# A change to a kernel

A Trainium2 kernel in raw Bass. Each change is traced through the code before it is run; then its result is given, and at the end why.

## The inputs

From the reference program:

~~~python
D_MODEL = 1024
BATCH = 1
SEQ = 256
DEPTH = 1
HEAD_DIM = 64
BRANCH_WIDTH = D_MODEL // 2
N_BRANCHES = 4
N_HEADS = BRANCH_WIDTH // HEAD_DIM
SSM_HEADS = N_HEADS
SSM_GROUPS = 2
SSM_STATE = 128
SSM_CONV = 4
SSM_CHUNK = 256
SSM_BC = SSM_GROUPS * SSM_STATE
SSM_CONV_DIM = BRANCH_WIDTH + 2 * SSM_BC
MOBA_BLOCK = 256
MOBA_TOPK = 3
MOBA_Q_CHUNK = 64
FOX_Q_BLOCK = 128
SWA_WINDOW = 128
SWA_KV_HEADS = 2
REL_BUCKETS = 32
REL_MAX_EXACT = REL_BUCKETS // 2
REL_MAX_DISTANCE = 1024
N_BIAS_HEADS = 2 * N_HEADS
D_FF = 256 * math.ceil(8 * D_MODEL / 3 / 256)
NORM_EPS = 1e-6
SPLIT_SIZES = (
    BRANCH_WIDTH,
    SSM_CONV_DIM,
    SSM_HEADS,
    3 * BRANCH_WIDTH,
    3 * BRANCH_WIDTH,
    N_HEADS,
    BRANCH_WIDTH,
    2 * SWA_KV_HEADS * HEAD_DIM,
    N_BRANCHES * D_MODEL,
)
D_IN_PROJ = sum(SPLIT_SIZES)
SPLIT_POINTS = [int(v) for v in np.cumsum(SPLIT_SIZES)[:-1]]
CHUNK = 64
Q_BLOCK = 128
N_MIX_HEADS = D_MODEL // HEAD_DIM
RWKV_DECAY_LORA = 64
def setup_inputs(seed=0):
    out = dict(first_inputs(seed))
    for name, value in second_inputs(seed + 1).items():
        if name != "x":
            out[name + "_2"] = value
    return out
def setup_inputs(seed=0):
    import zlib
    import numpy as np
    out = dict(_drawn_inputs(seed))
    spreads = {}
    factors = {'conv_b': 3.3,
     'sinks': 2.795,
     'rwkv_w2_2': 6.622,
     'rwkv_a0_2': 4.159,
     'rwkv_k_k_2': 118.866,
     'rwkv_k_a_2': 3.15,
     'rwkv_gn_g_2': 15.496,
     'rwkv_gn_b_2': 39.949,
     'mla_q_norm_g_2': 8.0,
     'mla_kv_norm_g_2': 8.0,
     'mla_q_qk_g_2': 8.0,
     'mla_k_qk_g_2': 8.0,
     'gdn_o_norm_g_2': 13.124,
     'ln_ffn_g_2': 3.564,
     'rwkv_r_k_2': 4.069}
    for name, (base, spread) in spreads.items():
        noise = np.random.default_rng([zlib.crc32(name.encode()), seed]).standard_normal(out[name].shape)
        drawn = base * np.exp(spread * noise) if base else spread * noise
        out[name] = jnp.asarray(drawn.astype(out[name].dtype))
    for name, factor in factors.items():
        out[name] = (out[name] * factor).astype(out[name].dtype)
    return out
~~~

## The kernel

This version passes the check below. Parts that the changes do not touch are left out, as marked.

~~~python
from contextlib import ExitStack
import concourse.bass as bass
from concourse import mybir
F32 = mybir.dt.float32
F32R = mybir.dt.float32r
I32 = mybir.dt.int32
ALU = mybir.AluOpType
ACT = mybir.ActivationFunctionType
AX_X = mybir.AxisListType.X
P = 128
S = 256
TT = S // P
D = 1024
KD = D // P
HD = 64
NH = 8
BW = 512
EPS = 1e-6
# ... lines 19 to 23 left out
RH = 6
MH, QK, NOPE, ROPE = 4, 96, 64, 32
NM = 2 * RH
LEVELS = 7
# ... lines 28 to 84 left out
E_HALF = 0.6065306597126334
# ... lines 86 to 88 left out
TOKEN_CHUNKS = [("in1", 5), ("in1", 9), ("in1", 10), ("out1", 0), ("out1", 1), ("out2", 0), ("out2", 1)]
# ... lines 90 to 93 left out
def ring(names, banks, start=0):
    return [(name, banks[(start + k) % len(banks)]) for k, name in enumerate(names)]
HIGH = [4, 5, 6, 7]
ALL8 = [4, 5, 6, 7, 0, 1, 2, 3]
FILLS = norm_fills(0) + [(("table",), 4)]
FILLS += [(("dt_T",), 5), (("xs_T", 0), 6), (("xs_T", 1), 7), (("cb", 0), 4), (("cb", 1), 5)]
FILLS += [(("y_T", 0, b), JOB_AT["gate", 6, b] % 4) for b in range(2)]
# ... lines 101 to 108 stand in the diff
def matrix(c, h):
    n = c * 3 + h // 2
    return 4 * (n // 2) + 2 * (h % 2) + n % 2
PLACES = sorted((matrix(c, h), c, h) for c in range(2) for h in range(RH))
BETWEEN = {("rw", 1): [("av", 0), ("av", 1)], ("rw", 2): [("gq_r", 0), ("gq_r", 1)], ("rw", 3): [("gk_r", 0), ("gk_r", 1)],
# ... lines 114 to 139 left out
def build(nc, x, weights, params, params2, consts, tables, rel_bias, norm_final, positions, table_dram, out):
    with ExitStack() as ctx:
# ... lines 142 to 144 left out
        def sem(name):
            if name not in sems:
                sems[name] = ctx.enter_context(nc.semaphore(name))
            return sems[name]
# ... lines 149 to 155 left out
        RING_LOW = [over(f"RING_LOW{i}", f"weights{i}", 0, [SLOT]) for i in range(NRING)]
        X = sb("X", [P, TT, D])
        HN = placed("HN", [P, TT, D])
# ... lines 159 to 161 left out
        NF = sb("NF", [P, D])
# ... lines 163 to 165 left out
        STAT = sb("STAT", [P, 64])
        SM8 = placed("SM8", [P, 1792])
        DECAY_PARTS = over("DECAY_PARTS", "SM8", 1280, [512])
# ... lines 169 to 172 left out
        ARENA = placed("ARENA", [P, 26112])
        OVER_HT, OVER_HN = over("OVER_HT", "HT", 0, [KD, S]), over("OVER_HN", "HN", 0, [KD, S])
        FIRST_HIGH, FIRST_LOW = over("FIRST_HIGH", "BIAS", 0, [KD, S]), over("FIRST_LOW", "BIAS", KD * S, [KD, S])
# ... lines 176 to 201 left out
        def prm2(name, j=0, n=1):
            a = P2COL[name][0] + j
            return P2[:, a:a + n]
# ... lines 205 to 215 left out
        ones = cst("ones")
# ... lines 217 to 238 left out
        RZ = area(0, 11, S)
        LO, K3, V3, R3 = RZ[:, 0:2, :], RZ[:, 2:5, :], RZ[:, 5:8, :], RZ[:, 8:11, :]
        A3, KK, GM, BON, GG, LW, G3, E3, T3 = [area(2816 + 768 * i, 3, S) for i in range(9)]
# ... lines 242 to 261 left out
        KROWS, NROWS = HN[0:HD, 1, 768:896], HN[0:HD, 1, 896:1024]
        LATE_ROWS, HEADS = NF[:, 512:896], NF[:, 896:992]
# ... lines 264 to 266 left out
        CQF, SQM = area(15872, 3, S), area(16640, 3, S)
        KR = area(17408, TT, ROPE)
        QM, KM = area(17472, 8, QK), area(18240, 8, QK)
        VM = area(19008, TT, MH * HD)
        SQQ = area(19520, 8, QK)
        QTm, KTm = area(20288, MH, S), area(21312, MH, S)
        COS, SIN, ROT = area(22336, TT, 16), area(22368, TT, 16), area(19520, 4, 128)
# ... lines 274 to 281 left out
        def fill_arrived(eng, name):
            eng.wait_ge(sem("fills_written"), FILL_AT[name] + 1)
            return bank_of(name)
        def fill_out(ins, name):
            ins.then_inc(sem(f"fill_out{FILLS[FILL_AT[name]][1]}"), 1)
        def wait_fill_out(eng, name):
            f = FILL_AT[name]
            eng.wait_ge(sem(f"fill_out{FILLS[f][1]}"), FILL_USES[f] + 1)
        def job_arrived(eng, job):
            eng.wait_ge(sem("jobs_written"), JOB_AT[job] + 1)
            return job_bank(job)
        def job_out(ins, job):
            ins.then_inc(sem(f"job_out{JOB_AT[job] % 4}"), 1)
        def wait_job_out(eng, job):
            j = JOB_AT[job]
            eng.wait_ge(sem(f"job_out{j % 4}"), j // 4 + 1)
        def piece_parts(k):
            kind, i, _ = PIECES[k]
            rows = 4 if (kind, i) in TOKEN_CHUNKS else {"branch": 4, "down1": 2, "down2": 2}.get(kind, KD)
# ... lines 301 to 307 left out
        def piece_source(k):
            kind, i, j = PIECES[k]
            width = CHUNKS[CHUNK_AT[kind, i]][2]
            rows = {"branch": 4, "down1": width // D, "down2": width // D}.get(kind, KD)
# ... lines 312 to 332 left out
        def gate_parts(p):
# ... lines 334 to 336 left out
            low = RING_LOW[slot][:, cut].rearrange("p (k n) -> p k n", k=2)
# ... lines 338 to 384 left out
        SUMSQ, MEANSQ, RMS, RSTD = [STAT[:, 2 * i:2 * i + 2] for i in range(4)]
        HALF_SUMS = STAT[:, 54:62].rearrange("p (q t c) -> p q t c", q=2, t=TT)
        TWO_SUMS, TWO_SCALES = [STAT[:, a:a + 4].rearrange("p (t q) -> p t q", t=TT) for a in (0, 4)]
        SPARE = STAT[:, 62:63]
        JUNK = {1: area(0, 4, 512), 4: area(8192, 4, 512)}
        JUNK2 = [area(9728, 512)] + [SM8[:, 512 * i:512 * (i + 1)] for i in range(2)]
        TOKEN_NORMS = {0: 0, 1: 1, 2: 2, 4: 3}
# ... lines 392 to 397 stand in the diff
        QKSS = area(22500, 16)
        POSF = area(22516, 2)
        SPX, DECAY, ACUM, FCUM, SPT = [SM8[0:NH, a:b] for a, b in ((0, 512), (512, 768), (768, 1024), (1024, 1280), (1280, 1792))]
        BETA, GCUM, EGCUM, EKEND, GAX, GSPT, GLOG = [SM8[0:RH, a:b] for a, b in (
            (0, 256), (256, 512), (512, 768), (768, 896), (1024, 1280), (1280, 1536), (1536, 1792))]
        @block.tensor
        def _(pe):
            state = {"fill": 0, "job": 0, "operand": None}
            def wait_operand(k):
                if state["operand"] is not None:
                    if k % 2 == 0:
                        wait_fill_out(pe, (*state["operand"], k // 2))
                    if k == KD - 1:
                        state["operand"] = None
            def open_fill(name):
                f = state["fill"]
                assert FILLS[f][0] == name, (FILLS[f], name)
                b = FILLS[f][1]
                if FILL_USES[f]:
                    pe.wait_ge(sem(f"fill_out{b}"), FILL_USES[f])
                return BK[b]
# ... lines 419 to 424 left out
            def close_fill(ins):
                state["fill"] += 1
                ins.then_inc(sem("fills_written"), 1)
            def open_job(job):
                j = state["job"]
                assert JOBS[j] == job, (JOBS[j], job)
                if j >= 4:
                    pe.wait_ge(sem(f"job_out{j % 4}"), j // 4)
                return BK[j % 4]
            def close_job(ins):
                state["job"] += 1
                ins.then_inc(sem("jobs_written"), 1)
            def chunk(kind, i, k, n):
                slot, turn = weight_slots(kind, i)
                pe.wait_ge(sem(f"weights_in{slot}"), 16 * turn)
                return rings[slot][:, 0:k * n].rearrange("p (k n) -> p k n", k=k)
            def product_f(o, w, a, n=P):
                for k in range(KD):
                    wait_operand(k)
                    ins = pe.matmul(o, w[:, k, a:a + n], HT[:, k, :], start=(k == 0), stop=(k == KD - 1))
                return ins
# ... lines 446 to 462 left out
            def split_piece(kind, i, j):
                k = PIECE_AT[kind, i, j]
                pe.wait_ge(sem("pieces_split"), k + 1)
                return piece_parts(k)
            def product3(o, left, right, first=True, last=True, at=0):
                n = len(left[0])
                for k in range(n):
                    wait_operand(at + k)
                    for a, b in ((0, 0), (0, 1), (1, 0)):
# ... lines 472 to 486 stand in the diff
                for t in range(2):
                    ins = product_f(o[:, t * S:(t + 1) * S], w, (2 * j + t) * P)
                close_job(ins)
            def t_half(kind, i, j, high, low, ready=None):
                w = split_piece(kind, i, j)
                for tt in range(TT):
                    if j == 0:
                        o = open_job((kind, i, tt))
# ... lines 495 to 519 left out
            for n, low in enumerate(("first_low_by_pool", "first_low_by_dve")):
                pe.wait_ge(sem(low), 1)
# ... lines 522 to 709 left out
            def down(kind, high, low, nk, ready, fills):
                o = [bank_of((fills, b)) for b in range(4)]
                for b in range(4):
                    f = FILL_AT[fills, b]
                    pe.wait_ge(sem(f"fill_out{FILLS[f][1]}"), FILL_USES[f])
                def part(c, k, b):
# ... lines 716 to 749 left out
            stream2 = (IN2_HIGH, IN2_LOW)
            w = split_piece("in2", 0, 0)
            o = open_job(("in2", 0, 0))
            for t in range(2):
                ins = product3(o[:, t * S:(t + 1) * S], [[part[:, k, t * P:(t + 1) * P] for k in range(KD)] for part in w],
                               [[part[:, k, :] for k in range(KD)] for part in stream2])
            close_job(ins)
            w = split_piece("in2", 0, 1)
            o = open_job(("in2", 0, 1))
            product3(o[:, 0:S], [[part[:, k, 0:P] for k in range(KD)] for part in w],
                     [[part[:, k, :] for k in range(KD)] for part in stream2])
            for tt in range(TT):
                ins = product3(o[:, S + tt * ROPE:S + (tt + 1) * ROPE],
# ... lines 763 to 769 stand in the diff
                    for n, t in enumerate(tiles):
                        yield o[:, n * S:(n + 1) * S], t, t == tiles[-1]
            def head_sums(names, src, ready, count):
                pe.wait_ge(sem(ready), count)
                for o, t, last in tile_slots(names):
# ... lines 775 to 786 stand in the diff
            for n, tiles in enumerate(((0, 1), (2,))):
                banks = open_halves(("lora", 2 * n), ("lora", 2 * n + 1))
                for j, t in enumerate(tiles):
                    for pb, o in zip((0, HD), banks):
                        ins = pe.matmul(o[:, j * S:(j + 1) * S], prm2("w2a2", t * P, P)[pb:pb + HD, :],
# ... lines 792 to 818 stand in the diff
                        ins = pe.matmul(o[32 * c:32 * c + 32, :], HEADS[:, 32 * t:32 * t + 32], src[:, t, c * P:(c + 1) * P],
                                        start=(t == 0), stop=(t == 2))
                return ins
            pe.wait_ge(sem("rw_squares"), 1)
            pe.wait_ge(sem("heads_by_pool"), 1)
            pe.wait_ge(sem("selectors_by_act"), 1)
            close_fill(row_sums(open_fill(("kk_ss",))[:, 0:P], T3))
            close_job(product_f(open_job(("in2", 3, 1))[:, 0:S], w, 2 * P))
            o = open_job(("in2", 3, 2))
            for k in range(KD):
                for t, pb in enumerate((0, 32)):
                    ins = pe.matmul(o[pb:pb + RH, 0:S], w[:, k, 384 + RH * t:384 + RH * (t + 1)], HT[:, k, :],
# ... lines 831 to 869 left out
            pe.wait_ge(sem("heads_done"), NP + MH)
# ... lines 871 to 939 left out
            def pair_rows(t):
# ... lines 941 to 980 left out
            def decays():
                pe.wait_ge(sem("gdn_parts"), 1)
                for g in range(3):
                    o = open_fill(("decay", g))
                    for n in range(4):
                        m, c, h = PLACES[4 * g + n]
                        rows = DECAY_PARTS[:, c * P:(c + 1) * P]
# ... lines 988 to 1046 left out
            def delta_after(lv):
# ... lines 1048 to 1054 left out
                elif lv == 3:
# ... lines 1056 to 1065 left out
                    pe.wait_ge(sem("rw_squares"), 3)
# ... lines 1067 to 1076 left out
            def inverse(fam, part, after=None):
# ... lines 1078 to 1095 left out
                for g in range(3):
                    wait_fill_out(pe, (fam, "t", LEVELS - 2, g))
# ... lines 1098 to 1103 left out
                for g in range(3):
                    wait_fill_out(pe, (fam, "p", LEVELS - 1, g))
# ... lines 1106 to 1111 left out
            def wait_inverse(fam):
                for g in range(3):
                    wait_fill_out(pe, (fam, "tt", LEVELS - 1, g))
# ... lines 1115 to 1126 left out
            for b in range(4):
                pe.wait_ge(sem(f"fill_out{b}"), sum(bank == b for _, bank in FILLS))
# ... lines 1129 to 1198 left out
        def _(act):
# ... lines 1200 to 1206 left out
            def root(n, src, dst, ready, done):
                act.wait_ge(sem(ready), n)
                act.activation(dst, src, ACT.Sqrt).then_inc(sem(done), 1)
            def warm_root():
                act.activation(SPARE, SMALL[0], ACT.Sqrt)
# ... lines 1212 to 1239 left out
            def scale_second(m):
                act.wait_ge(sem("token_scales"), 2 * TOKEN_NORMS[m] + 2)
                src, scale = (HN, TWO_SCALES[:, 1, 1:2]) if m == 2 else (X, RSTD[:, 1:2])
                act.activation(HN[:, 1, 512:D], src[:, 1, 512:D], ACT.Copy, scale=scale).then_inc(sem("hn1_second"), 1)
            def split_high(k):
                if k >= len(PIECES):
                    return
                kind, i, _ = PIECES[k]
                slot, turn = weight_slots(kind, i)
                act.wait_ge(sem(f"weights_in{slot}"), 16 * turn)
                if PIECES[k] == ("in2", 0, 0):
                    act.wait_ge(sem("hidden_split"), FF1_CHUNKS)
                elif PIECES[k] == ("in2", 0, 1):
                    fill_arrived(act, ("down1", 3))
                elif PIECES[k][0:2] in (("down1", 5), ("down2", 7)):
                    wait_piece_used(act, k - (3 if PIECES[k] in OWN_PARTS else 2))
                elif k >= 2 and kind != "out2":
                    wait_piece_used(act, k - 2)
                act.activation(piece_parts(k)[0], piece_source(k), ACT.Copy).then_inc(sem("pieces_high"), 1)
            def norm_gains(n):
                gain = [prm("norm_mix", 0, 8), prm("norm_ffn", 0, 8), prm("ln_mix", 0, 8), prm("ln_ffn", 0, 8)][n]
                high = (FIRST_HIGH, OVER_HT, IN2_HIGH, OVER_HT)[n]
# ... lines 1262 to 1276 left out
            def gate_high(p):
# ... lines 1278 to 1283 left out
                high, _, src = gate_parts(p)
                act.activation(high, src, ACT.Copy).then_inc(sem("gate_high"), 1)
            def conv_tap(n, release=True):
                job, half, _ = conv_tile(n)
                w, bias = conv_weights(n)
# ... lines 1289 to 1299 left out
                if half and release:
                    act.wait_ge(sem("conv_tap"), n + 1)
                    act.sem_inc(sem(f"job_out{JOB_AT[job] % 4}"), 1)
# ... lines 1303 to 1314 left out
            def take_fill(name, dst, n, scale=1.0, rows=P):
                o = fill_arrived(act, name)
                fill_out(act.activation(dst, o[0:rows, 0:n], ACT.Copy, scale=scale), name)
            def flat(t):
                return t.rearrange("p a b -> p (a b)")
            def softplus_parts(k, t):
                act.wait_ge(sem("sp_minus_abs"), k + 1)
                act.activation(t, t, ACT.Exp).then_inc(sem("sp_exp"), 1)
# ... lines 1323 to 1340 left out
            act.activation(EALOG[0:NH, :], prm("a_log")[0:NH, :], ACT.Exp).then_inc(sem("a_ready"), 1)
# ... lines 1342 to 1357 left out
            def exps(u):
# ... lines 1359 to 1368 left out
                if br == 0:
                    act.activation(p, s, ACT.Exp).then_inc(sem("probs_ready"), 1)
# ... lines 1371 to 1377 left out
            def take_probs_T(u):
# ... lines 1379 to 1383 left out
                act.activation(PT_[:, u % 2, :], probsT_bank(u)[:, 0:384], ACT.Copy).then_inc(sem("probsT_by_act"), 1)
# ... lines 1385 to 1409 left out
            def y_high(i):
# ... lines 1411 to 1424 left out
                act.activation(flat(YT_HIGH[i % 2]), flat(YB[i]), ACT.Copy).then_inc(sem("y_high"), 1)
# ... lines 1426 to 1432 left out
            act.dma_start(P2[:, 0:NP2], params2).then_inc(sem("params2_in"), 16)
# ... lines 1434 to 1455 left out
            for c in range(FF1_CHUNKS):
# ... lines 1457 to 1464 left out
                act.activation(flat(HID1_HIGH[:, 2 * c:2 * c + 2, :]), HF1[:, c % 2, :], ACT.Copy)\
                    .then_inc(sem("hidden_high"), 1)
            in2 = PIECE_AT["in2", 0, 0]
            warm_root()
            for k in range(PIECE_AT["down1", 0, 0] + 2, in2 + 1):
                split_high(k)
            for tt in range(TT):
                for dc in range(2):
                    half_squares(2, tt, dc)
                token_root(2, tt)
            scale_second(2)
# ... lines 1476 to 1493 stand in the diff
                stage_readers.append(("shift_by_dve", shifts[0]))
                n = len(tiles) * S
                act.activation(STG[:, k % 2, 0:n], o[:, 0:n], ACT.Copy)
                for n, rt in enumerate(tiles):
# ... lines 1498 to 1519 stand in the diff
                o = fill_arrived(act, ("lora", n))
# ... lines 1521 to 1540 stand in the diff
            for n, dst in enumerate((QTm, KTm)):
                for b in range(2):
                    take_fill(("mla_T", 2 * n + b), flat(dst[0:QK, 2 * b:2 * b + 2, :]), 512, rows=QK)
            for u in range(NU, NU + MH + 1):
                if NU < u < NU + MH:
# ... lines 1546 to 1548 left out
                if u < NU + MH:
# ... lines 1550 to 1554 left out
                if u == NU:
                    act.wait_ge(sem("sp_minus_abs"), 2)
                    act.activation(GSPT, GSPT, ACT.Exp).then_inc(sem("sp_exp"), 1)
# ... lines 1558 to 1568 left out
            act.activation(E3[:, :, :], GM[:, :, :], ACT.Exp, scale=-1.0).then_inc(sem("decay_exp"), 1)
            act.wait_ge(sem("decay_exp"), 2)
            act.activation(GM[:, :, :], GM[:, :, :], ACT.Exp).then_inc(sem("decay_exp"), 1)
# ... lines 1572 to 1576 left out
            for src, dst in zip((GQ, GK), GSQ):
                act.activation(dst[:, :, :], src[:, :, :], ACT.Square).then_inc(sem("gdn_squares"), 1)
# ... lines 1579 to 1585 left out
            for g in range(6):
# ... lines 1587 to 1592 left out
                act.activation(STRICT["rw"][:, 2 * g:2 * g + 2, :], o[:, :, 1, :], ACT.Copy).then_inc(sem("strict_by_act"), 1)
# ... lines 1594 to 1599 left out
            def inverse(fam, part, after=None):
# ... lines 1601 to 1613 left out
                act.activation(VD[fam][HD:P, :, :], UM[fam][HD:P, :, :], ACT.Copy).then_inc(sem("halves_by_act"), 1)
# ... lines 1615 to 1618 left out
            def rwkv_between(lv):
# ... lines 1620 to 1622 left out
                elif lv == 5:
                    for g in range(3):
                        wait_fill_out(act, ("decay", g))
                        m = GAT[:, 4 * g:4 * g + 4, :]
                        act.activation(m, m, ACT.Exp).then_inc(sem("gdn_decay_exp"), 1)
# ... lines 1628 to 1637 left out
            def delta_between(lv):
                if lv == 2:
                    take_fill(("sa", 1), SA[:, 1, :], 384)
                elif lv == 4:
                    act.activation(OVER_HN[:, 3:5, :], YT2[:, 3:5, :], ACT.Copy).then_inc(sem("y2_high"), 1)
            def delta_after(lv):
# ... lines 1644 to 1652 left out
                elif lv == 5:
                    act.wait_ge(sem("y2_ready"), 1)
                    act.activation(OVER_HN[:, 0:3, :], YT2[:, 0:3, :], ACT.Copy).then_inc(sem("y2_high"), 1)
# ... lines 1656 to 1664 left out
            for name, a, b in ((("o", 0), 0, 2), (("o", 1), 2, 3)):
                o = fill_arrived(act, name)
                act.activation(flat(GQ[:, a:b, :]), o[:, 0:(b - a) * S], ACT.Square).then_inc(sem("o_squares"), 1)
            row_roots(("o_ss",), KROWS, P, 1.0 / HD, 0)
            for t in range(3):
                act.wait_ge(sem("y2_ready"), 2 + t)
                act.activation(OVER_HN[:, 5 + t, :], YT2[:, 5 + t, :], ACT.Copy).then_inc(sem("y2_high"), 1)
# ... lines 1672 to 1698 left out
        def _(dve):
            steps = [0]
            def link(ins):
                steps[0] += 1
                ins.then_inc(sem("dve_steps"), 1)
                dve.wait_ge(sem("dve_steps"), steps[0])
            def bc(ap, shape):
                return ap.to_broadcast(shape)
            def flat(t):
                return t.rearrange("p a b -> p (a b)")
# ... lines 1709 to 1736 left out
            def split_low(k):
                if k >= len(PIECES):
                    return
                dve.wait_ge(sem("pieces_high"), k + 1)
                high, low = piece_parts(k)
                dve.tensor_tensor(low, piece_source(k), high.bitcast(F32), ALU.subtract)\
                    .then_inc(sem("pieces_split"), 1)
            def norm_gains(n):
                gain = [prm("norm_mix", 0, 8), prm("norm_ffn", 0, 8), prm("ln_mix", 0, 8), prm("ln_ffn", 0, 8)][n]
                high, low = {0: (FIRST_HIGH, FIRST_LOW), 2: (IN2_HIGH, IN2_LOW)}.get(n, (OVER_HT, OVER_HN))
# ... lines 1747 to 1801 left out
            for n in range(2):
                dve.tensor_copy(high[:, 4 * n:4 * n + 4, :], src[:, 4 * n:4 * n + 4, :]).then_inc(sem("first_high"), 1)
# ... lines 1804 to 1828 left out
            dve.wait_ge(sem("a_ready"), 1)
            dve.tensor_scalar(DECAY, SPX[:, 0:S], EALOG[0:NH, :], -1.0, ALU.mult, ALU.mult).then_inc(sem("dt_ready"), 1)
# ... lines 1831 to 1838 left out
            rows = SM8[0:NH, 768:1280]
# ... lines 1840 to 1858 left out
            def gate_low(p):
# ... lines 1860 to 1862 left out
                high, low, src = gate_parts(p)
                dve.tensor_tensor(low, src, high.bitcast(F32), ALU.subtract).then_inc(sem("gate_split"), 1)
# ... lines 1865 to 1920 left out
            def normalise_ssd(p):
# ... lines 1922 to 1925 left out
                elif p == 12:
                    dve.wait_ge(sem("ya_sums"), 2)
                    dve.tensor_scalar(MEANSQ, SUMSQ, 1.0 / BW, EPS, ALU.mult, ALU.add).then_inc(sem("ya_means"), 1)
# ... lines 1929 to 2015 left out
            for c in range(FF1_CHUNKS):
# ... lines 2017 to 2027 left out
                dve.sem_inc(sem(f"job_out{JOB_AT['ffn1', c, 1] % 4}"), 1)
# ... lines 2029 to 2045 left out
            dve.wait_ge(sem("params2_in"), 16)
# ... lines 2047 to 2049 left out
            dve.tensor_scalar(one_minus_mu[:, :], prm2("mu", 0, 11), -1.0, 1.0, ALU.mult, ALU.add)\
                .then_inc(sem("params2_ready"), 1)
            link(dve.tensor_copy(POSF, POS[:, :]))
            for tt in range(TT):
                link(dve.tensor_scalar(SIN[:, tt, :], prm2("inv_freq", 0, 16), POSF[:, tt:tt + 1], None, ALU.mult))
            turns, ang = flat(COS), flat(SIN)
            link(dve.tensor_scalar(turns, ang, 0.15915494309189535, ROUND, ALU.mult, ALU.add))
            link(dve.tensor_scalar(turns, turns, -ROUND, None, ALU.add))
            for part in (TWO_PI_A, TWO_PI_B, TWO_PI_C):
                link(dve.scalar_tensor_tensor(out=ang, in0=turns, scalar=-part, in1=ang, op0=ALU.mult, op1=ALU.add))
            link(dve.tensor_scalar(ang, ang, 3.1415925, -3.1415925, ALU.min, ALU.max))
            link(dve.scalar_tensor_tensor(out=turns, in0=ang, scalar=-1.0, in1=ang, op0=ALU.mult, op1=ALU.max))
# ... lines 2062 to 2069 stand in the diff
                    z = RZ[:, rt, 1:S]
                    ins = dve.scalar_tensor_tensor(out=z, in0=o[:, n * S:(n + 1) * S - 1], scalar=prm2("mu", rt), in1=z,
                                                   op0=ALU.mult, op1=ALU.add)
                ins.then_inc(sem("shift_by_dve"), 1)
            def squares(m, dst, name):
                dve.tensor_tensor(dst[:, :, :], m[:, :, :], m[:, :, :], ALU.mult).then_inc(sem(name), 1)
            def means(names, dst, scale, eps, done):
                for name, a, b in zip(names, (0, 2), (2, 3)):
                    o = fill_arrived(dve, name)
                    ins = dve.tensor_scalar(flat(dst[:, a:b, :]), o[:, 0:(b - a) * S], scale, eps, ALU.mult, ALU.add)
                    fill_out(ins, name)
                    wait_fill_out(dve, name)
# ... lines 2082 to 2128 stand in the diff
            wait_fill_out(dve, ("mla_q", 1))
            dve.wait_ge(sem("key_rope_by_pool"), 2)
            for n, m in enumerate((QM, KM)):
# ... lines 2132 to 2137 stand in the diff
            for n, (m, gain) in enumerate(((QM, "q_qk"), (KM, "k_qk"))):
                link(dve.tensor_tensor(m[:, :, :], m[:, :, :], bc(QKSS[:, 8 * n:8 * n + 8].unsqueeze(2), [P, 8, QK]),
                                       ALU.mult))
                link(dve.tensor_tensor(m[:, :, :], m[:, :, :], bc(prm2(gain, 0, QK).unsqueeze(1), [P, 8, QK]),
                                       ALU.mult))
                for tt in range(TT):
                    mt = m[:, tt * MH:(tt + 1) * MH, :]
                    c = bc(COS[:, tt, :].unsqueeze(1), [P, MH, 16])
                    s = bc(SIN[:, tt, :].unsqueeze(1), [P, MH, 16])
                    a, b = mt[:, :, NOPE:NOPE + 16], mt[:, :, NOPE + 16:QK]
                    r = [ROT[:, i, 0:64].rearrange("p (h w) -> p h w", h=MH) for i in range(4)]
                    dve.tensor_tensor(r[0], a, c, ALU.mult)
                    dve.tensor_tensor(r[1], b, s, ALU.mult)
                    dve.tensor_tensor(r[2], a, s, ALU.mult)
                    link(dve.tensor_tensor(r[3], b, c, ALU.mult))
# ... lines 2153 to 2158 stand in the diff
            link(dve.tensor_copy(GAX, o[32:32 + RH, 0:S]))
            dve.tensor_scalar(GAX, GAX, prm2("g_dtb")[0:RH, :], None, ALU.add)
            job_out(dve.tensor_copy(BETA, o[0:RH, 0:S]), ("in2", 3, 2))
            wait_job_out(dve, ("in2", 3, 2))
            dve.sem_inc(sem("beta_in"), 1)
            def delta_rule_rows(u):
# ... lines 2165 to 2172 left out
                elif u == NU + 2:
                    dve.wait_ge(sem("sp_ln"), 2)
                    link(dve.scalar_tensor_tensor(out=GAX, in0=GAX, scalar=0.0, in1=GSPT, op0=ALU.max, op1=ALU.add))
                    dve.wait_ge(sem("a_ready"), 2)
# ... lines 2177 to 2181 left out
                elif u == NU + 3:
                    dve.wait_ge(sem("gdn_cumulated"), 1)
                    high = DECAY_PARTS[0:RH, 0:S]
# ... lines 2185 to 2187 left out
            def key_factors():
                wait_fill_out(dve, ("kk_ss",))
                dve.reciprocal(KROWS, KROWS).then_inc(sem("norm_rows"), 1)
# ... lines 2191 to 2198 left out
                ins.then_inc(sem("rw_squares"), 1)
            dve.wait_ge(sem("residual_by_pool"), TT)
# ... lines 2201 to 2217 left out
            dve.tensor_tensor(KK[:, :, :], KK[:, :, :], E3[:, :, :], ALU.mult).then_inc(sem("alpha_ready"), 1)
            conv_taps(12)
            dve.wait_ge(sem("decay_exp"), 3)
            dve.tensor_tensor(A3[:, :, :], A3[:, :, :], E3[:, :, :], ALU.mult).then_inc(sem("rw_factors"), 1)
# ... lines 2222 to 2239 left out
            dve.wait_ge(sem("selectors_by_act"), 1)
# ... lines 2241 to 2280 left out
            def rwkv_between(lv):
                if lv == 1:
                    for tt in range(TT):
                        dve.tensor_scalar(X[:, tt, :], X[:, tt, :], TWO_SCALES[:, tt, 0:1], None, ALU.mult)
                    wait_fill_out(dve, ("rw_g", 0))
                    wait_fill_out(dve, ("rw_g", 1))
# ... lines 2287 to 2336 left out
            def delta_between(lv):
# ... lines 2338 to 2356 left out
                elif lv == 4:
                    wait_fill_out(dve, ("gn_ss",))
                    dve.reciprocal(NROWS, NROWS).then_inc(sem("norm_rows"), 1)
# ... lines 2360 to 2385 left out
            dve.reciprocal(GROWS, GROWS).then_inc(sem("norm_rows"), 1)
# ... lines 2387 to 2414 left out
            dve.reciprocal(KROWS, KROWS).then_inc(sem("norm_rows"), 1)
# ... lines 2416 to 2419 left out
            for name, tiles in ((("o_r", 0), (0, 1)), (("o_r", 1), (2,))):
# ... lines 2421 to 2426 left out
                dve.wait_ge(sem("y2_ready"), 2 + tiles[-1])
                dve.sem_inc(sem(f"fill_out{FILLS[FILL_AT[name]][1]}"), 1)
# ... lines 2429 to 2449 left out
        def _(pool):
# ... lines 2451 to 2488 left out
            for tt in range(TT):
                pool.wait_ge(sem("half_sums"), 4 + 4 * (tt + 1))
                pool.tensor_tensor(X[:, tt, :], X[:, tt, :], NF[:, :], ALU.mult).then_inc(sem("residual_by_pool"), 1)
# ... lines 2492 to 2500 left out
            pool.wait_ge(sem("params2_in"), 16)
            pool.wait_ge(sem("residual_by_pool"), TT)
# ... lines 2503 to 2507 left out
            ins.then_inc(sem("heads_by_pool"), 1)
# ... lines 2509 to 2514 left out
            pool.wait_ge(sem("rw_squares"), 2)
            pool.wait_ge(sem("decay_exp"), 3)
            pool.tensor_tensor(K3[:, :, :], K3[:, :, :], E3[:, :, :], ALU.mult)
            pool.tensor_tensor(R3[:, :, :], R3[:, :, :], GM[:, :, :], ALU.mult).then_inc(sem("factors_by_pool"), 1)
# ... lines 2519 to 2557 left out
def kernel(**inputs):
# ... lines 2559 to 2597 left out
    def rows(v, at=0):
# ... lines 2599 to 2608 left out
    levels = []
# ... lines 2610 to 2613 left out
    pair_rows = np.zeros((P, 3 * P), f32)
# ... lines 2615 to 2638 left out
    after = np.where(key >= t, 0.0, NEG)
# ... lines 2640 to 2659 left out
~~~

## The check

Each version is built for the chip and then run in the instruction-level simulator with its race detector on. The run must end, and the outputs must be finite and agree with the reference within bounds. A version can fail by a data race, a semaphore race, a deadlock, NaN or inf, wrong values, a read of memory that it has not written, or a refusal by the build. The simulator fills memory that was never written with NaN and refuses most reads of bytes that still belong to an earlier tile.

## Change 1, to the kernel above

~~~diff
--- before.py
+++ after.py
@@ -101,8 +101,8 @@
 FILLS += [(("mix_T", b), 4 + b) for b in range(4)]
 FILLS += norm_fills(1) + [(("down1", b), 4 + b) for b in range(4)]
 FILLS += norm_fills(2)
-FILLS += ring([("mla_ss",), ("lora", 0), ("lora", 1), ("lora", 2), ("lora", 3), ("rw_g", 0), ("rw_g", 1),
-               ("mla_q", 0), ("mla_q", 1), ("mla_kv", 0), ("mla_kv", 1), ("kk_ss",)]
+FILLS += ring([("mla_ss",), ("mla_q", 0), ("mla_q", 1), ("mla_kv", 0), ("mla_kv", 1),
+               ("lora", 0), ("lora", 1), ("lora", 2), ("lora", 3), ("rw_g", 0), ("rw_g", 1), ("kk_ss",)]
               + [("mla_T", b) for b in range(4)], HIGH)
 HALVES = [(0, 1), (2, 3), (4, 5)]
 BY_B, BY_K = [[(kind, g) for both in HALVES for g in both] for kind in ("by_b", "by_k")]
@@ -392,6 +392,7 @@
         NEGM, RSUM, RREC, ESINK = [STAT[:, 8 + 4 * i:12 + 4 * i].rearrange("p (u t) -> p u t", u=2) for i in range(4)]
         DTT = STAT[:, 24:40]
         NSINK = STAT[:, 40:48]
+        LATENT = STAT[:, 40:44].rearrange("p (g t) -> p g t", g=2)
         EGC = STAT[:, 48:51]
         EALOG = STAT[:, 51:52]
         SMALL = [STAT[:, 52 + i:53 + i] for i in range(2)]
@@ -472,15 +473,17 @@
                         ins = pe.matmul(o, left[a][k], right[b][k], start=(first and k == 0 and a + b == 0),
                                         stop=(last and k == n - 1 and a == 1))
                 return ins
+            def f_job_split(kind, i, j, high, low):
+                w = split_piece(kind, i, j)
+                o = open_job((kind, i, j))
+                for t in range(2):
+                    ins = product3(o[:, t * S:(t + 1) * S],
+                                   [[part[:, k, t * P:(t + 1) * P] for k in range(KD)] for part in w],
+                                   [[part[:, k, :] for k in range(KD)] for part in (high, low)])
+                close_job(ins)
             def f_jobs_split(kind, i, high=OVER_HT, low=OVER_HN):
                 for j in range(2):
-                    w = split_piece(kind, i, j)
-                    o = open_job((kind, i, j))
-                    for t in range(2):
-                        ins = product3(o[:, t * S:(t + 1) * S],
-                                       [[part[:, k, t * P:(t + 1) * P] for k in range(KD)] for part in w],
-                                       [[part[:, k, :] for k in range(KD)] for part in (high, low)])
-                    close_job(ins)
+                    f_job_split(kind, i, j, high, low)
             def f_job(kind, i, j):
                 w = chunk(kind, i, KD, 4 * P)
                 o = open_job((kind, i, j))
@@ -763,7 +766,27 @@
                                [[part[:, k, tt * P:(tt + 1) * P] for k in range(KD)] for part in stream2],
                                [[part[:, k, P:P + ROPE] for k in range(KD)] for part in w])
             close_job(ins)
-            f_jobs_split("in2", 1, *stream2)
+            f_job_split("in2", 1, 0, *stream2)
+            wait_job_out(pe, ("in2", 0, 0))
+            wait_job_out(pe, ("in2", 0, 1))
+            o = open_fill(("mla_ss",))
+            for n, tiles in enumerate(((0, 1), (2,))):
+                for tt in range(TT):
+                    for t in tiles:
+                        ins = pe.matmul(o[:, 2 * n + tt:2 * n + tt + 1], SQM[:, t, tt * P:(tt + 1) * P], ones[:, 0:1],
+                                        start=(t == tiles[0]), stop=(t == tiles[-1]))
+            close_fill(ins)
+            for tt in range(TT):
+                o = open_fill(("mla_q", tt))
+                for t in range(2):
+                    ins = pe.matmul(o[:, 0:MH * QK], CQF[:, t, tt * P:(tt + 1) * P],
+                                    prm2("uq", t * 384, 384), start=(t == 0), stop=(t == 1))
+                close_fill(ins)
+            for tt in range(TT):
+                o = open_fill(("mla_kv", tt))
+                close_fill(pe.matmul(o[:, :], CQF[:, 2, tt * P:(tt + 1) * P], prm2("ukv", 0, 512),
+                                     start=True, stop=True))
+            f_job_split("in2", 1, 1, *stream2)
             def tile_slots(names):
                 for name, tiles in zip(names, ((0, 1), (2,))):
                     o = open_fill(name)
@@ -775,12 +798,6 @@
                     ins = pe.matmul(o, prm2("blockones", 0, P), src[:, t, :], start=True, stop=True)
                     if last:
                         close_fill(ins)
-            wait_job_out(pe, ("in2", 0, 0))
-            wait_job_out(pe, ("in2", 0, 1))
-            o = open_fill(("mla_ss",))
-            for t in range(2):
-                pe.matmul(o[:, 0:S], ones[:, 0:P], SQM[:, t, :], start=(t == 0), stop=(t == 1))
-            close_fill(pe.matmul(o[:, S:2 * S], ones[:, 0:P], SQM[:, 2, :], start=True, stop=True))
             f_jobs_split("in2", 2, *stream2)
             pe.wait_ge(sem("stream_by_pool"), 1)
             pe.wait_ge(sem("lora_by_act"), 1)
@@ -792,27 +809,16 @@
                                         LO[pb:pb + HD, 0, :], start=True, stop=True)
                         if t == tiles[-1]:
                             close_fill(ins)
+            w = chunk("in2", 3, KD, 396)
+            o = open_job(("in2", 3, 0))
+            for t in range(2):
+                ins = product_f(o[:, t * S:(t + 1) * S], w, t * P)
+            close_job(ins)
             pe.wait_ge(sem("lora_by_dve"), 1)
             for o, t, last in tile_slots([("rw_g", 0), ("rw_g", 1)]):
                 ins = pe.matmul(o, prm2("g2", t * P, P), LO[:, 1, :], start=True, stop=True)
                 if last:
                     close_fill(ins)
-            pe.wait_ge(sem("latents_ready"), 1)
-            for tt in range(TT):
-                o = open_fill(("mla_q", tt))
-                for t in range(2):
-                    ins = pe.matmul(o[:, 0:MH * QK], CQF[:, t, tt * P:(tt + 1) * P],
-                                    prm2("uq", t * 384, 384), start=(t == 0), stop=(t == 1))
-                close_fill(ins)
-            for tt in range(TT):
-                o = open_fill(("mla_kv", tt))
-                close_fill(pe.matmul(o[:, :], CQF[:, 2, tt * P:(tt + 1) * P], prm2("ukv", 0, 512),
-                                     start=True, stop=True))
-            w = chunk("in2", 3, KD, 396)
-            o = open_job(("in2", 3, 0))
-            for t in range(2):
-                ins = product_f(o[:, t * S:(t + 1) * S], w, t * P)
-            close_job(ins)
             def row_sums(o, src):
                 for c in range(2):
                     for t in range(3):
@@ -1476,18 +1482,29 @@
             norm_gains(2)
             split_high(in2 + 1)
             split_high(in2 + 2)
+            act.wait_ge(sem("params2_in"), 16)
+            o = job_arrived(act, ("in2", 0, 0))
+            for t in range(2):
+                act.activation(CQF[:, t, :], o[:, t * S:(t + 1) * S], ACT.Copy, scale=prm2("q_norm", t))
+            job_out(act.activation(flat(SQM[:, 0:2, :]), o[:, :], ACT.Square), ("in2", 0, 0))
+            act.wait_ge(sem("params2_ready"), 1)
+            rows, levels = prm2("pair_rows", 0, 384), prm2("levels", 0, LEVELS * P).rearrange("p (l w) -> p l w", l=LEVELS)
+            act.wait_ge(sem("residual_by_pool"), TT)
+            act.activation(LATE_ROWS[0:32, :], rows[HD:HD + 32, :], ACT.Copy)
+            act.activation(LATE_ROWS[32:HD, :], rows[0:32, :], ACT.Copy)
+            act.activation(levels[HD:P, 0:5, 0:HD], levels[HD:P, 0:5, HD:P], ACT.Copy).then_inc(sem("selectors_by_act"), 1)
+            act.wait_ge(sem("angles_ready"), 1)
+            act.activation(SIN[:, :, :], SIN[:, :, :], ACT.Sin)
+            act.activation(COS[:, :, :], COS[:, :, :], ACT.Sin).then_inc(sem("sincos_ready"), 1)
+            act.activation(EALOG[0:RH, :], prm2("g_alog")[0:RH, :], ACT.Exp).then_inc(sem("a_ready"), 1)
             split_high(in2 + 3)
-            o = job_arrived(act, ("in2", 0, 0))
-            act.activation(flat(CQF[:, 0:2, :]), o[:, :], ACT.Copy)
-            job_out(act.activation(flat(SQM[:, 0:2, :]), o[:, :], ACT.Square), ("in2", 0, 0))
             o = job_arrived(act, ("in2", 0, 1))
-            act.activation(CQF[:, 2, :], o[:, 0:S], ACT.Copy)
+            act.activation(CQF[:, 2, :], o[:, 0:S], ACT.Copy, scale=prm2("kv_norm"))
             act.activation(SQM[:, 2, :], o[:, 0:S], ACT.Square)
             job_out(act.activation(flat(KR), o[:, S:S + TT * ROPE], ACT.Copy), ("in2", 0, 1))
+            warm_root()
             def shift_tiles(i, j, tiles):
                 shifts[0] += 1
-                if i == 1:
-                    split_high(in2 + 2 * i + j + 2)
                 o = job_arrived(act, ("in2", i, j))
                 k = len(stage_readers)
                 act.wait_ge(sem(stage_readers[k - 2][0]), stage_readers[k - 2][1])
@@ -1498,22 +1515,20 @@
                     ins = act.activation(RZ[:, rt, :], o[:, n * S:(n + 1) * S], ACT.Copy, scale=one_minus_mu[:, rt:rt + 1])
                 job_out(ins, ("in2", i, j))
             shifts = [0]
-            act.wait_ge(sem("params2_ready"), 1)
-            rows, levels = prm2("pair_rows", 0, 384), prm2("levels", 0, LEVELS * P).rearrange("p (l w) -> p l w", l=LEVELS)
-            act.wait_ge(sem("residual_by_pool"), TT)
-            act.activation(LATE_ROWS[0:32, :], rows[HD:HD + 32, :], ACT.Copy)
-            act.activation(LATE_ROWS[32:HD, :], rows[0:32, :], ACT.Copy)
-            act.activation(levels[HD:P, 0:5, 0:HD], levels[HD:P, 0:5, HD:P], ACT.Copy).then_inc(sem("selectors_by_act"), 1)
-            act.wait_ge(sem("angles_ready"), 1)
-            act.activation(SIN[:, :, :], SIN[:, :, :], ACT.Sin)
-            act.activation(COS[:, :, :], COS[:, :, :], ACT.Sin).then_inc(sem("sincos_ready"), 1)
-            act.activation(EALOG[0:RH, :], prm2("g_alog")[0:RH, :], ACT.Exp).then_inc(sem("a_ready"), 1)
+            root(1, LATENT[:, :, :], LATENT[:, :, :], "latent_means", "latent_roots")
+            split_high(in2 + 4)
+            act.wait_ge(sem("latents_ready"), 1)
+            for tt in range(TT):
+                o = fill_arrived(act, ("mla_q", tt))
+                fill_out(act.activation(flat(QM[:, tt * MH:(tt + 1) * MH, :]), o[:, 0:MH * QK], ACT.Copy,
+                                        scale=LATENT[:, 0, tt:tt + 1]), ("mla_q", tt))
             shift_tiles(1, 0, (0, 1))
+            split_high(in2 + 5)
             shift_tiles(1, 1, (2, 3))
+            root(1, QKSS, QKSS, "qk_means", "qk_roots")
             act.wait_ge(sem("shift_by_dve"), 1)
             act.activation(LO[0:HD, 0, :], LO[0:HD, 0, :], ACT.Tanh)
             act.activation(LO[:, 1, :], LO[:, 1, :], ACT.Tanh, scale=0.5).then_inc(sem("lora_by_act"), 1)
-            root(1, SQM[:, :, :], SQM[:, :, :], "latent_means", "latent_roots")
             shift_tiles(2, 0, (4, 5))
             shift_tiles(2, 1, (6, 7))
             for n, (dst, bias, tiles) in enumerate(((LW, "w0", (0, 1)), (A3, "a0", (0, 1)), (LW, "w0", (2,)), (A3, "a0", (2,)))):
@@ -1521,20 +1536,17 @@
                 for j, t in enumerate(tiles):
                     ins = act.activation(dst[:, t, :], o[:, j * S:(j + 1) * S], ACT.Tanh, scale=0.5, bias=prm2(bias, t))
                 fill_out(ins, ("lora", n))
+            def row_roots(name, rows, n, scale, eps):
+                o = fill_arrived(act, name)
+                fill_out(act.activation(rows, o[0:HD, 0:n], ACT.Sqrt, bias=SMALL[eps][0:HD, :], scale=scale), name)
+            shift_tiles(3, 0, (8, 9))
             take_fill(("rw_g", 0), flat(GG[:, 0:2, :]), 512, 0.5)
             take_fill(("rw_g", 1), GG[:, 2, :], S, 0.5)
-            for tt in range(TT):
-                take_fill(("mla_q", tt), flat(QM[:, tt * MH:(tt + 1) * MH, :]), MH * QK)
+            act.wait_ge(sem("heads_by_pool"), 1)
+            row_roots(("kk_ss",), KROWS, P, 1.0, 0)
             act.wait_ge(sem("decay_sums"), 1)
             act.activation(EGC, G3[:, :, P + HD - 1], ACT.Exp)
             act.activation(E3[:, :, :], E3[:, :, :], ACT.Exp).then_inc(sem("decay_exp"), 1)
-            def row_roots(name, rows, n, scale, eps):
-                o = fill_arrived(act, name)
-                fill_out(act.activation(rows, o[0:HD, 0:n], ACT.Sqrt, bias=SMALL[eps][0:HD, :], scale=scale), name)
-            root(1, QKSS, QKSS, "qk_means", "qk_roots")
-            act.wait_ge(sem("heads_by_pool"), 1)
-            row_roots(("kk_ss",), KROWS, P, 1.0, 0)
-            shift_tiles(3, 0, (8, 9))
             shift_tiles(3, 1, (10,))
             act.wait_ge(sem("beta_in"), 1)
             act.activation(BETA, BETA, ACT.Tanh, scale=0.5).then_inc(sem("beta_tanh"), 1)
@@ -2062,8 +2074,6 @@
             dve.tensor_scalar(turns, turns, -1.0, 1.5707963267948966, ALU.mult, ALU.add)\
                 .then_inc(sem("angles_ready"), 1)
             def shift_tiles(i, j, tiles):
-                if i == 1:
-                    split_low(in2 + 2 * i + j + 2)
                 wait_job_out(dve, ("in2", i, j))
                 o = STG[:, STAGED["in2", i, j] % 2, :]
                 for n, rt in enumerate(tiles):
@@ -2082,47 +2092,22 @@
                 dve.sem_inc(sem(done), 1)
             split_low(in2 + 2)
             split_low(in2 + 3)
-            shift_tiles(1, 0, (0, 1))
-            shift_tiles(1, 1, (2, 3))
-            dve.wait_ge(sem("lora_by_act"), 1)
-            dve.tensor_scalar(LO[:, 1, :], LO[:, 1, :], 1.0, None, ALU.add).then_inc(sem("lora_by_dve"), 1)
             o = fill_arrived(dve, ("mla_ss",))
-            dve.tensor_scalar(SQM[:, 0, :], o[:, 0:S], 1.0 / 256, EPS, ALU.mult, ALU.add)
-            link(dve.tensor_scalar(SQM[:, 2, :], o[:, S:2 * S], 1.0 / 128, EPS, ALU.mult, ALU.add))
-            fill_out(dve.tensor_copy(SQM[:, 1, :], SQM[:, 0, :]), ("mla_ss",))
+            dve.tensor_scalar(LATENT[:, 0, :], o[:, 0:2], 1.0 / 256, EPS, ALU.mult, ALU.add)
+            fill_out(dve.tensor_scalar(LATENT[:, 1, :], o[:, 2:4], 1.0 / 128, EPS, ALU.mult, ALU.add), ("mla_ss",))
             wait_fill_out(dve, ("mla_ss",))
             dve.sem_inc(sem("latent_means"), 1)
             dve.wait_ge(sem("latent_roots"), 1)
-            link(dve.reciprocal(SQM[:, :, :], SQM[:, :, :]))
-            for t, gain in enumerate((prm2("q_norm", 0), prm2("q_norm", 1), prm2("kv_norm"))):
-                ins = dve.scalar_tensor_tensor(out=CQF[:, t, :], in0=CQF[:, t, :], scalar=gain, in1=SQM[:, t, :],
-                                               op0=ALU.mult, op1=ALU.mult)
-            ins.then_inc(sem("latents_ready"), 1)
-            shift_tiles(2, 0, (4, 5))
-            shift_tiles(2, 1, (6, 7))
-            for n in range(4):
-                wait_fill_out(dve, ("lora", n))
-            link(dve.tensor_scalar(LW[:, :, :], LW[:, :, :], -0.5 * E_HALF, -0.5 * E_HALF, ALU.mult, ALU.add))
-            link(dve.tensor_scalar(A3[:, :, :], A3[:, :, :], 0.5, 0.5, ALU.mult, ALU.add))
-            for t in range(3):
-                for c in range(2):
-                    ins = dve.tensor_tensor_scan(G3[:, t, c * P:(c + 1) * P], ones[:, 0:P],
-                                                 LW[:, t, c * P:(c + 1) * P], 0.0, ALU.mult, ALU.add)
-            link(ins)
-            g4 = flat(G3).rearrange("p (m w) -> p m w", m=6)
-            link(dve.tensor_tensor(flat(GM).rearrange("p (m w) -> p m w", m=6), g4,
-                                   bc(g4[:, :, HD - 1:HD], [P, 6, P]), ALU.subtract))
-            dve.tensor_tensor(E3[:, :, :], GM[:, :, :], LW[:, :, :], ALU.subtract).then_inc(sem("decay_sums"), 1)
-            for t in range(3):
-                ins = dve.tensor_scalar(KK[:, t, :], K3[:, t, :], prm2("k_k", t), None, ALU.mult)
-            link(ins)
-            squares(KK, T3, "rw_squares")
+            dve.reciprocal(LATENT[:, :, :], LATENT[:, :, :]).then_inc(sem("latents_ready"), 1)
+            split_low(in2 + 4)
+            shift_tiles(1, 0, (0, 1))
+            dve.wait_ge(sem("latents_ready"), 1)
             for tt in range(TT):
                 o = fill_arrived(dve, ("mla_kv", tt))
                 kv = o[:, :].rearrange("p (h w) -> p h w", h=MH)
-                dve.tensor_copy(KM[:, tt * MH:(tt + 1) * MH, 0:NOPE], kv[:, :, 0:NOPE])
-                fill_out(dve.tensor_copy(VM[:, tt, :].rearrange("p (h w) -> p h w", h=MH), kv[:, :, NOPE:2 * NOPE]),
-                         ("mla_kv", tt))
+                dve.tensor_scalar(KM[:, tt * MH:(tt + 1) * MH, 0:NOPE], kv[:, :, 0:NOPE], LATENT[:, 1, tt:tt + 1], None, ALU.mult)
+                fill_out(dve.tensor_scalar(VM[:, tt, :].rearrange("p (h w) -> p h w", h=MH), kv[:, :, NOPE:2 * NOPE],
+                                           LATENT[:, 1, tt:tt + 1], None, ALU.mult), ("mla_kv", tt))
             wait_fill_out(dve, ("mla_kv", 0))
             wait_fill_out(dve, ("mla_kv", 1))
             wait_fill_out(dve, ("mla_q", 0))
@@ -2132,6 +2117,10 @@
                 link(dve.tensor_tensor(SQQ[:, :, :], m[:, :, :], m[:, :, :], ALU.mult))
                 link(dve.tensor_reduce(QKSS[:, 8 * n:8 * n + 8], SQQ[:, :, :], AX_X, ALU.add))
             dve.tensor_scalar(QKSS, QKSS, 1.0 / QK, EPS, ALU.mult, ALU.add).then_inc(sem("qk_means"), 1)
+            split_low(in2 + 5)
+            shift_tiles(1, 1, (2, 3))
+            dve.wait_ge(sem("lora_by_act"), 1)
+            dve.tensor_scalar(LO[:, 1, :], LO[:, 1, :], 1.0, None, ALU.add).then_inc(sem("lora_by_dve"), 1)
             dve.wait_ge(sem("qk_roots"), 1)
             link(dve.reciprocal(QKSS, QKSS))
             dve.wait_ge(sem("sincos_ready"), 1)
@@ -2153,6 +2142,25 @@
                     dve.tensor_tensor(a, r[0], r[1], ALU.subtract)
                     link(dve.tensor_tensor(b, r[2], r[3], ALU.add))
             dve.sem_inc(sem("mla_qk_ready"), 1)
+            shift_tiles(2, 0, (4, 5))
+            shift_tiles(2, 1, (6, 7))
+            for t in range(3):
+                ins = dve.tensor_scalar(KK[:, t, :], K3[:, t, :], prm2("k_k", t), None, ALU.mult)
+            link(ins)
+            squares(KK, T3, "rw_squares")
+            for n in range(4):
+                wait_fill_out(dve, ("lora", n))
+            link(dve.tensor_scalar(LW[:, :, :], LW[:, :, :], -0.5 * E_HALF, -0.5 * E_HALF, ALU.mult, ALU.add))
+            link(dve.tensor_scalar(A3[:, :, :], A3[:, :, :], 0.5, 0.5, ALU.mult, ALU.add))
+            for t in range(3):
+                for c in range(2):
+                    ins = dve.tensor_tensor_scan(G3[:, t, c * P:(c + 1) * P], ones[:, 0:P],
+                                                 LW[:, t, c * P:(c + 1) * P], 0.0, ALU.mult, ALU.add)
+            link(ins)
+            g4 = flat(G3).rearrange("p (m w) -> p m w", m=6)
+            link(dve.tensor_tensor(flat(GM).rearrange("p (m w) -> p m w", m=6), g4,
+                                   bc(g4[:, :, HD - 1:HD], [P, 6, P]), ALU.subtract))
+            dve.tensor_tensor(E3[:, :, :], GM[:, :, :], LW[:, :, :], ALU.subtract).then_inc(sem("decay_sums"), 1)
             shift_tiles(3, 0, (8, 9))
             shift_tiles(3, 1, (10,))
             o = job_arrived(dve, ("in2", 3, 2))
~~~

### Trace

1. Hunks in order.
- FILLS: mla_q and mla_kv move ahead of lora in the HIGH ring.
- LATENT: a new view of STAT[:, 40:44], inside NSINK.
- PE: f_job_split is factored out. mla_ss becomes four one-column groups, and mla_q and mla_kv run between jobs (1,0) and (1,1). Job (3,0) moves between lora and rw_g.
- ACT: CQF takes its gain at evacuation. Selectors, Sin and EALOG move up, pieces in2+4 and in2+5 are split outside shift_tiles, QM is scaled by LATENT, and kk_ss is taken before decay_sums.
- DVE: LATENT replaces SQM as the statistic, KM and VM are scaled, and the q/k section precedes the shifts of jobs (2,*). The KK product and its squares move directly after shift (2,1), ahead of the lora work.

2. Fill banks. The ring gives mla_ss 4, q0 5, q1 6, kv0 7, kv1 4, lora0 5, lora1 6, lora2 7, lora3 4, rw_g0 5, rw_g1 6, kk_ss 7, mla_T 4 to 7. The PE text opens ss, q0, q1, kv0, kv1, lora, rw_g, kk_ss, which matches the `assert FILLS[f][0] == name` order. kv1 needs mla_ss released from bank 4; DVE does that at the LATENT evacuation before it waits for any kv. lora0 needs q0 out (ACT), and lora2 and lora3 need kv0 and kv1 out (DVE). The list still has 16 entries, so later bank positions are unchanged.

3. Does the new interleaving deadlock? With in2 as base, (1,0) is in2+2, (1,1) in2+3, (2,0) in2+4 and (2,1) in2+5.
- ACT splits in2+3 after evacuating (0,0); that waits for piece in2+1, which PE uses before (1,0). ACT then evacuates (0,1), which PE awaits before mla_ss.
- DVE runs split_low(in2+2), split_low(in2+3), then takes mla_ss and signals latent_means. ACT takes the roots, DVE the reciprocal, and latents_ready follows.
- ACT's split in2+4 waits for (1,0) to be used, already done. Its split in2+5 waits for (1,1), which PE issues after kv1, and kv1 needs only mla_ss out.
- DVE's qk_means needs q0 and q1 from ACT, taken before shift (1,0). DVE's split_low(in2+5) follows qk_means, while ACT's split_high(in2+5) precedes its wait on qk_means.
No cycle appears on the printed lines.

4. The late part. PE runs lora, (3,0), rw_g, kk_ss, (3,1). ACT runs lora, shift (3,0), rw_g, kk_ss, decay_sums, shift (3,1). Job (3,0) reuses the bank of (1,0), released in ACT's shift (1,0). kk_ss needs rw_squares, which DVE now gives before its lora waits, so ACT waiting for kk_ss before decay_sums holds nothing up. DVE's shift (3,0) comes after decay_sums, and ACT's shift (3,1) needs only DVE's reader of (2,1). This closes.

5. mla_ss in one bank. For n=0, tt=0 the tiles 0 and 1 write column 0 with start on tile 0 and stop on tile 1; then column 1; then columns 2 and 3 with one matmul each. Each start clears the bank's bits but not its data, as the Trainium skill's PSUM page says, and every group is finished before the next begins. No group is damaged. Output is [128, 1], with columns 0:2 for q and 2:4 for kv, as DVE reads them.

6. Arithmetic. The gain is per latent feature, which is a partition of CQF; `scale=prm2("q_norm", t)` is therefore right, after `act.wait_ge(sem("params2_in"), 16)`. SQM squares the raw PSUM values. The rms factor is per token, which is a partition of QM, KM and VM, so scaling after the product is equivalent. The [P, 1] fp32 scalars are legal on both engines.

7. LATENT ordering. `wait_fill_out(dve, ("mla_ss",))` covers both DVE writes before latent_means. The root and reciprocal are chained by semaphores. After the reciprocal, DVE itself reads LATENT only after `dve.wait_ge(sem("latents_ready"), 1)`, its own increment. So a same-engine read after write gets a wait here, just as `link` gives one elsewhere. NSINK's readers are in unprinted attention lines of the first layer; they are not judged.

8. QM, KM, VM and SQQ are now written while PE still reads IN2_HIGH and IN2_LOW for (1,1) and (2,*). Before, QM, VM, SQQ and the columns 0:NOPE of KM were written after the lora matmuls. The placement of IN2_HIGH and IN2_LOW is left out, so an overlap with 17472 to 20288 cannot be decided.

9. The moved KK block. The new lines are
`shift_tiles(2, 0, (4, 5))`, `shift_tiles(2, 1, (6, 7))`, then
`dve.tensor_scalar(KK[:, t, :], K3[:, t, :], prm2("k_k", t), None, ALU.mult)`.
K3 is RZ[:, 2:5, :], so t=0, 1, 2 read tiles 2, 3 and 4. Who writes them last? DVE's shift writes `z = RZ[:, rt, 1:S]`. Tiles 2 and 3 come from shift (1,1), followed by `link(dve.reciprocal(QKSS, QKSS))`, a completion wait on a later instruction of the in-order queue. Those two are covered.

10. Tile 4 comes from DVE's shift (2,0). That call ends with `ins.then_inc(sem("shift_by_dve"), 1)`, and DVE does not wait on it. Does anything between there and KK t=2 wait for it indirectly? The only DVE wait is `wait_job_out(dve, ("in2", 2, 1))`, met by ACT's job_out in its shift (2,1). There ACT waits for `stage_readers[k - 2]`; the readers run (1,0), (1,1), (2,0), (2,1), so for (2,1) this is shift (1,1), not (2,0). ACT waits on nothing else between its two (2,*) calls. The write of RZ[:, 4, 1:S] therefore has no completion edge to the read of K3[:, 2, :].

11. Did the former order have the edge? There, after shift (2,1) came the lora waits and `link(dve.tensor_scalar(LW...))`, `link(...A3...)`, the linked scan and the linked GM, and only then KK. Those links completed every earlier DVE instruction. The move puts KK ahead of them, and its own `link(ins)` comes after the read.

12. Is queue order enough? The Trainium skill's VectorE page says the DRAIN does not make a same-engine read after write safe, and that the compiler treats such a pair as needing a semaphore. It also says one intervening op removed the stale values measured on the chip. Here the writes of tiles 5, 6 and 7 and two KK products intervene, so values would probably be right. A race detector that goes by semaphores still sees two unordered accesses, and this kernel's links and self-waits fit that requirement.

13. Weighing. No deadlock, bank fault or wrong arithmetic is found. The one missing edge, shift (2,0) writing tile 4 then KK reading it, is present on every schedule because it depends on no timing. The residual doubt is whether the detector counts far-apart same-queue accesses as ordered. The forecast is a data race on RZ tile 4.

Verdict before the run: it fails with a data race (chance of passing: 27 in 100).

### Result

The version failed with a data race.

~~~text
RaceCondition: Single-core race (core 0)
READ(ARENA) without proper synchronization with prior op WRITE(ARENA) which is DVE instruction #566, but this READ is only synchronized with DVE instructions through #565.
Prior Instruction I-9730 : DVE TensorScalarPtr wait:S[job_out0]>=22 out=[dt.float32@ARENA_set+1025:[[26112, 128], [1, 255]]] in=[dt.float32@ARENA_set+22784:[[26112, 128], [1, 255]], dt.float32@BIAS_set+4:[[4096, 128], [1, 1]], dt.float32@ARENA_set+1025:[[26112, 128], [1, 255]]] op0=AluOpType.mult reverse0=False op1=AluOpType.add reverse1=False apply_transpose=False is_tensor_scalar_addr=False is_scalar_tensor_tensor=True is_tensor_tensor_scan=False negate_second_output=False 
Current Instruction I-9737 : DVE TensorScalarPtr out=[dt.float32@ARENA_set+4096:[[26112, 128], [1, 256]]] in=[dt.float32@ARENA_set+1024:[[26112, 128], [1, 256]], dt.float32@BIAS_set+19:[[4096, 128], [1, 1]]] op0=AluOpType.mult reverse0=False op1=AluOpType.bypass reverse1=False apply_transpose=False is_tensor_scalar_addr=False is_scalar_tensor_tensor=False is_tensor_tensor_scan=False negate_second_output=False  update:S[dve_steps]++1
~~~

## Trying a fix

Step 10 found it: write I-9730 (#566, ARENA+1025) is the tile 4 shift, and read I-9737 (ARENA+1024, output 4096) is KK t=2, synchronized only through #565. DVE needs a completion wait before the KK loop; count 4 also covers shift (2,1).

~~~diff
--- before.py
+++ after.py
@@ -2145,4 +2145,5 @@
             shift_tiles(2, 0, (4, 5))
             shift_tiles(2, 1, (6, 7))
+            dve.wait_ge(sem("shift_by_dve"), 4)
             for t in range(3):
                 ins = dve.tensor_scalar(KK[:, t, :], K3[:, t, :], prm2("k_k", t), None, ALU.mult)
~~~

Shifts (1,0), (1,1), (2,0) and (2,1) give exactly four increments, all issued before the wait, so it cannot deadlock; the fifth follows it. Completion of the fourth covers the earlier tile 4 write in the in-order queue. The remaining risk is a fault hidden by the first: the earlier writes of KK and T3, or the late readers of KROWS and the stream, rest partly on left-out lines. A pass is likelier than not. Chance of passing: 80 in 100.

The patched version passed the check.

The pass confirms that the missing completion wait was the only fault the check found; the patched version was not run on a chip. The patch cures the fault and keeps the whole change. The count of 4 also waits for shift (2,1), whose tiles 6 and 7 the `KK` products do not read; the increment that the fault lacks is the third, from shift (2,0). The printed code shows no second place to mend.

## Why change 1 failed

The rule behind the message: a read on the same engine needs a wait or an explicit drain that shows the write complete, the wait being on the write, on a later compute instruction of the same in-order queue, or on another engine that has itself waited for one of these. The links on LW, A3, the scan and GM gave it before the change. The Trainium skill's VectorE page agrees that the compiler wants a semaphore here. It measured stale data gone after one intervening DVE op; five stand here, so a chip would likely read right values (not run).

The trace in hindsight. Step 10 decided it, and it holds. Step 11 named the links lost by the move, and step 12 counted the five intervening instructions; both hold.

The result settles the doubt of steps 12 and 13: the detector counts conflicting DVE accesses, even far apart on the queue, as unordered unless a completion wait or an explicit drain orders them. The pass of the patched version shows that the check raises nothing over NSINK in step 7 or over the IN2 buffers in step 8. Both steps rested on left-out lines and were marked so.

To carry over. When a block is moved ahead of linked instructions on the same engine, trace each tile it reads to an explicit drain or to a completion wait on its last writer, on a later compute instruction of that writer's queue, or on another engine that has itself waited for one of these, since the links it passed may have been the only ones.
